# # Tail of the last expert: earlier final-gain tiles and residual seeding, transposes moved to other PSUM banks, row-split weight loads, a smaller first output store

A Trainium2 kernel in Tile, reviewed for correctness before it was run.

## The reference

~~~python
import math
import jax, jax.numpy as jnp
from jax import lax
import numpy as np
D_MODEL = 1024
BATCH = 1
SEQ = 512
DEPTH = 1
N_HEADS = 8
HEAD_DIM = D_MODEL // (2 * N_HEADS)
ATTN_WIDTH = N_HEADS * 2 * HEAD_DIM
ROT_DIM = HEAD_DIM // 4
ROPE_THETA = 500000.0
Q_BLOCK = 128
POOL_WINDOWS = (2, 4, 8, 16)
N_POOL_GROUPS = len(POOL_WINDOWS)
POOL_WIDTH = D_MODEL
POOL_GROUP_DIM = POOL_WIDTH // N_POOL_GROUPS
IN_COLS = POOL_WIDTH + 3 * ATTN_WIDTH + 2 * D_MODEL
N_EXPERTS = 16
EC_CAPACITY_FACTOR = 2
D_FF = ((8 * D_MODEL // 3 + 255) // 256) * 256
RMS_EPS = 1e-6
POS_OFFSET_MAX = 1024
kernel_name = "hybrid_pool_diffattn_ec_moe_encoder"
def rms_norm(x, g):
    xf = x.astype(jnp.float32)
    y = xf * lax.rsqrt(jnp.mean(xf * xf, axis=-1, keepdims=True) + RMS_EPS)
    return y.astype(x.dtype) * g
def pool_mixer(u, w_mix, scale):
    B, S, _ = u.shape
    ug = u.reshape(B, S, N_POOL_GROUPS, POOL_GROUP_DIM)
    cs = jnp.cumsum(ug.astype(jnp.float32), axis=1)
    cs = jnp.pad(cs, ((0, 0), (1, 0), (0, 0), (0, 0)))
    t = jnp.arange(S)
    outs = []
    for g, w in enumerate(POOL_WINDOWS):
        lo = jnp.clip(t - w // 2, 0, S)
        hi = jnp.clip(t + w // 2, 0, S)
        csg = cs[:, :, g]
        win = jnp.take(csg, hi, axis=1) - jnp.take(csg, lo, axis=1)
        cnt = (hi - lo).astype(jnp.float32)[None, :, None]
        pooled = (win / cnt).astype(u.dtype) - ug[:, :, g]
        outs.append(jnp.einsum('bsc,cd->bsd', pooled, w_mix[g]))
    return jnp.concatenate(outs, axis=-1) * scale
def rotary(x, pos):
    half = ROT_DIM // 2
    inv = ROPE_THETA ** (-jnp.arange(half, dtype=jnp.float32) * 2.0 / ROT_DIM)
    ang = pos.astype(jnp.float32)[..., None] * inv
    cos = jnp.cos(ang)[:, :, None, None, :]
    sin = jnp.sin(ang)[:, :, None, None, :]
    x1 = x[..., :half].astype(jnp.float32)
    x2 = x[..., half:ROT_DIM].astype(jnp.float32)
    r = jnp.concatenate([x1 * cos - x2 * sin, x2 * cos + x1 * sin], axis=-1).astype(x.dtype)
    return jnp.concatenate([r, x[..., ROT_DIM:]], axis=-1)
def diff_attention(q, k, v, lam):
    B, S = q.shape[:2]
    nb = S // Q_BLOCK
    qb = q.reshape(B, nb, Q_BLOCK, N_HEADS, 2, HEAD_DIM).transpose(1, 0, 2, 3, 4, 5)
    scale = HEAD_DIM ** -0.5
    def one_block(qblk):
        s = jnp.einsum('bqhmd,bkhmd->bhmqk', qblk, k, preferred_element_type=jnp.float32) * scale
        p = jax.nn.softmax(s, axis=-1)
        a = p[:, :, 0] - lam * p[:, :, 1]
        return jnp.einsum('bhqk,bkhe->bqhe', a.astype(v.dtype), v)
    o = lax.map(one_block, qb)
    return o.transpose(1, 0, 2, 3, 4).reshape(B, S, N_HEADS, 2 * HEAD_DIM)
def expert_choice_ffn(h, w_router, w_gate, w_up, w_down):
    B, S, D = h.shape
    cap = EC_CAPACITY_FACTOR * S // N_EXPERTS
    logits = jnp.einsum('bsd,de->bse', h, w_router, preferred_element_type=jnp.float32)
    aff = jax.nn.softmax(logits, axis=-1)
    vals, idx = lax.top_k(aff.transpose(0, 2, 1), cap)
    xs = jax.vmap(lambda hb, ib: hb[ib])(h, idx.reshape(B, -1)).reshape(B, N_EXPERTS, cap, D)
    g = jnp.einsum('becd,edf->becf', xs, w_gate)
    u = jnp.einsum('becd,edf->becf', xs, w_up)
    y = jnp.einsum('becf,efd->becd', jax.nn.silu(g) * u, w_down) * vals[..., None].astype(h.dtype)
    flat = (jnp.arange(B)[:, None, None] * S + idx).reshape(-1)
    out = jax.ops.segment_sum(y.reshape(-1, D), flat, num_segments=B * S)
    return out.reshape(B, S, D)
def setup_inputs(seed: int = 0) -> dict:
    key = jax.random.key(seed)
    ks = jax.random.split(key, 24)
    f32 = jnp.float32
    nrm = lambda k, shape, fan_in: jax.random.normal(k, shape, f32) * (fan_in ** -0.5)
    x = jax.random.normal(ks[0], (BATCH, SEQ, D_MODEL), f32)
    offsets = jax.random.randint(ks[1], (BATCH, 1), 0, POS_OFFSET_MAX, dtype=jnp.int32)
    positions = offsets + jnp.arange(SEQ, dtype=jnp.int32)[None, :]
    return {
        "x": x,
        "positions": positions,
        "g_mix": 1.0 + 0.02 * jax.random.normal(ks[2], (DEPTH, D_MODEL), f32),
        "w_in": nrm(ks[3], (DEPTH, D_MODEL, IN_COLS), D_MODEL),
        "w_pool_mix": nrm(ks[4], (DEPTH, N_POOL_GROUPS, POOL_GROUP_DIM, POOL_GROUP_DIM), POOL_GROUP_DIM),
        "pool_scale": 1.0 + 0.02 * jax.random.normal(ks[5], (DEPTH, POOL_WIDTH), f32),
        "w_pool_out": nrm(ks[6], (DEPTH, POOL_WIDTH, D_MODEL), POOL_WIDTH),
        "lam_q1": 0.1 * jax.random.normal(ks[7], (DEPTH, HEAD_DIM), f32),
        "lam_k1": 0.1 * jax.random.normal(ks[8], (DEPTH, HEAD_DIM), f32),
        "lam_q2": 0.1 * jax.random.normal(ks[9], (DEPTH, HEAD_DIM), f32),
        "lam_k2": 0.1 * jax.random.normal(ks[10], (DEPTH, HEAD_DIM), f32),
        "g_subln": 1.0 + 0.02 * jax.random.normal(ks[11], (DEPTH, 2 * HEAD_DIM), f32),
        "w_attn_out": nrm(ks[12], (DEPTH, ATTN_WIDTH, D_MODEL), ATTN_WIDTH),
        "w_out": nrm(ks[13], (DEPTH, D_MODEL, D_MODEL), D_MODEL),
        "g_ffn": 1.0 + 0.02 * jax.random.normal(ks[14], (DEPTH, D_MODEL), f32),
        "w_router": nrm(ks[15], (DEPTH, D_MODEL, N_EXPERTS), D_MODEL),
        "w_gate": nrm(ks[16], (DEPTH, N_EXPERTS, D_MODEL, D_FF), D_MODEL),
        "w_up": nrm(ks[17], (DEPTH, N_EXPERTS, D_MODEL, D_FF), D_MODEL),
        "w_down": nrm(ks[18], (DEPTH, N_EXPERTS, D_FF, D_MODEL), D_FF),
        "g_final": 1.0 + 0.02 * jax.random.normal(ks[19], (D_MODEL,), f32),
    }
def reference(x, positions, g_mix, w_in, w_pool_mix, pool_scale, w_pool_out, lam_q1, lam_k1,
              lam_q2, lam_k2, g_subln, w_attn_out, w_out, g_ffn, w_router, w_gate, w_up, w_down,
              g_final):
    B, S, _ = x.shape
    c_q = POOL_WIDTH
    c_k = c_q + ATTN_WIDTH
    c_v = c_k + ATTN_WIDTH
    c_gp = c_v + ATTN_WIDTH
    c_ga = c_gp + D_MODEL
    for l in range(DEPTH):
        lam_init = 0.8 - 0.6 * math.exp(-0.3 * l)
        h = rms_norm(x, g_mix[l])
        z = jnp.einsum('bsd,dc->bsc', h, w_in[l])
        u_pool = z[..., :c_q]
        q = z[..., c_q:c_k].reshape(B, S, N_HEADS, 2, HEAD_DIM)
        k = z[..., c_k:c_v].reshape(B, S, N_HEADS, 2, HEAD_DIM)
        v = z[..., c_v:c_gp].reshape(B, S, N_HEADS, 2 * HEAD_DIM)
        gate_pool = jax.nn.sigmoid(z[..., c_gp:c_ga])
        gate_attn = jax.nn.sigmoid(z[..., c_ga:])
        y_pool = jnp.einsum('bsc,cd->bsd', pool_mixer(u_pool, w_pool_mix[l], pool_scale[l]), w_pool_out[l])
        q = rotary(q, positions)
        k = rotary(k, positions)
        lam = (jnp.exp(jnp.sum(lam_q1[l].astype(jnp.float32) * lam_k1[l].astype(jnp.float32)))
               - jnp.exp(jnp.sum(lam_q2[l].astype(jnp.float32) * lam_k2[l].astype(jnp.float32)))
               + lam_init)
        o = diff_attention(q, k, v, lam)
        o = rms_norm(o, g_subln[l]) * (1.0 - lam_init)
        y_attn = jnp.einsum('bsc,cd->bsd', o.reshape(B, S, ATTN_WIDTH), w_attn_out[l])
        merged = gate_pool * y_pool + gate_attn * y_attn
        x = x + jnp.einsum('bsd,de->bse', merged, w_out[l])
        x = x + expert_choice_ffn(rms_norm(x, g_ffn[l]), w_router[l], w_gate[l], w_up[l], w_down[l])
    return rms_norm(x, g_final)
_drawn_inputs = setup_inputs
def setup_inputs(seed=0):
    import zlib
    import numpy as np
    out = dict(_drawn_inputs(seed))
    spreads = {}
    factors = {'g_mix': 2.764,
     'pool_scale': 4.224,
     'lam_k1': 3.179,
     'lam_q2': 6.756,
     'lam_k2': 8.0,
     'g_subln': 4.671,
     'g_ffn': 4.361,
     'g_final': 2.831}
    for name, (base, spread) in spreads.items():
        noise = np.random.default_rng([zlib.crc32(name.encode()), seed]).standard_normal(out[name].shape)
        drawn = base * np.exp(spread * noise) if base else spread * noise
        out[name] = __import__('jax').numpy.asarray(drawn.astype(out[name].dtype))
    for name, factor in factors.items():
        out[name] = (out[name] * factor).astype(out[name].dtype)
    return out
~~~

## The kernel before

This version passed the check below.

Parts that the change does not touch are left out, as marked.

~~~python
import math
from contextlib import ExitStack
import numpy as np
import concourse.bass as bass
import concourse.tile as tile
from concourse import mybir
from concourse.masks import make_identity
F32 = mybir.dt.float32
F32R = mybir.dt.float32r
I32 = mybir.dt.int32
AF = mybir.ActivationFunctionType
ALU = mybir.AluOpType
AX = mybir.AxisListType
PSUM = bass.MemoryType.PSUM
P = 128
S = 512
D = 1024
KT = D // P
NTT = S // P
NH = 8
HD = 64
F = 2816
FH = F // 2
NF = F // P
NFH = NF // 2
NE = 16
CAP = 64
EPS = 1e-6
ROT = 16
LAM_INIT = 0.8 - 0.6 * math.exp(-0.3 * 0)
WINDOWS = (2, 4, 8, 16)
CHUNKS = ((0, 512), (512, 512), (1024, 384))
TWO_PI = 2.0 * math.pi
C1 = 6.28125
C2 = TWO_PI - C1
MAGIC = 1.5 * 2.0 ** 23
PAD = 8
NRAW = 4
CFG = {'wu': 'GVGG',
# ... lines 40 to 50 left out
 'wv0': 'G',
 'qL': 'G',
 'ropeS': 'V',
 'radd': 'V',
 'e1': 'A',
 'mixL': 'V',
 'order': 1,
 'ga': ((), (), (), (), (), (), (0, 1), (2, 3, 4)),
 'pool': (2, 2, 2, 1, 1, 0, 0, 0),
 'fills': (1, 0.3, 2, 0.5, 2.5, 1.5, 2, 1, 0.5),
 'tabs': 1}
NS1, NS2 = 4, 3
F2 = 2 * F
EDGE = 8
LOW = 2048
DOWN = 4
Q = 256
NQ = D // Q
PARTS = (((0, 512), (512, 256)), ((768, 512), (1280, 128)))
KS = ([[(0, 3)], [(3, 3)], [(6, 2)]], [[(0, 4)], [(4, 2), (6, 2)]])
JS = ([(0, 3), (3, 4), (7, 4)], [(0, 6), (6, 5)], [(0, 6), (6, 5)], [(0, 4), (4, 4), (8, 2), (10, 1)])
def down_rows(b):
    lo, hi = 11 * b, 11 * (b + 1)
    out = []
    while lo < hi:
        if lo % 2 or hi - lo == 1:
            out.append((lo // 2, lo % 2))
            lo += 1
        else:
            out.append((lo // 2, None))
            lo += 2
    return out
def block_kernel(tc, a, out):
    nc = tc.nc
    V, A, G, T, SP = nc.vector, nc.scalar, nc.gpsimd, nc.tensor, nc.sync
    ctx = ExitStack()
    def pool(name, bufs=1, **kw):
        return tc.tile_pool(name=name, bufs=bufs, reuse_waits="tile", **kw)
# ... lines 89 to 91 left out
    ident = cst.tile([P, P], F32, name="ident")
    cv = cst.tile([P, 16], F32, name="cv")
    gv = cst.tile([P, 2, KT], F32, name="gv")
    invf, sgn2, ones1 = cv[:, 0:1], cv[:, 1:2], cv[:, 2:3]
    neghalf, halfpi = cv[:, 3:7], cv[:, 7:8]
    def rsqrt(dst, src, tmp, n):
        V.tensor_scalar(tmp, src, 1.0 / n, EPS, op0=ALU.mult, op1=ALU.add)
        G.tensor_tensor(dst, tmp, neghalf[:, 0:dst.shape[-1]], op=ALU.pow)
    def split(dst_h, dst_l, src, eng=None, scale=1.0):
        A.activation(dst_h, src, AF.Copy, scale=scale)
        if isinstance(scale, float):
            (eng or V).tensor_tensor(dst_l, src, dst_h.bitcast(F32), op=ALU.subtract)
        else:
            V.scalar_tensor_tensor(dst_l, src, scale, dst_h.bitcast(F32), op0=ALU.mult, op1=ALU.subtract)
    def mm3(ps, lh, ll, rh, rl, first, last):
        T.matmul(ps, lh, rh, start=first, stop=False)
        T.matmul(ps, lh, rl, start=False, stop=False)
        T.matmul(ps, ll, rh, start=False, stop=last)
    edge_r = ctx.enter_context(pool("edge_r", side="right"))
    edge_r.tile([P, EDGE], F32, name="edge")
# ... lines 112 to 115 left out
    psA_cm = tc.tile_pool(name="psA", bufs=2, space=PSUM, reuse_waits="tile")
    psA = psA_cm.__enter__()
    hT = p1.tile([P, 2, KT, S], F32R, name="hT")
    Ct = p1.tile([P, S], F32, name="Ct")
    St = p1.tile([P, S], F32, name="St")
    rbc = p1.tile([P, S], F32, name="rbc")
    rn = p1.tile([P, NTT], F32, name="rn")
    nlam = p1.tile([P, 1], F32, name="nlam")
    psc = p1.tile([P, KT], F32, name="psc")
    gs = p1.tile([P, 1], F32, name="gs")
    msum = p1.tile([P, KT, S], F32, name="msum")
    def bank(tag):
        return psA.tile([P, S], F32, name=tag, tag=tag)
# ... lines 129 to 135 left out
    def load_next():
        src, n, eng = queue[len(loaded)]
        hl = pair_tile()
        for c0 in range(0, n, S):
            c = slice(c0, c0 + S)
            raw = wraw[nraw[0] % NRAW]
            nraw[0] += 1
            SP.dma_start(raw, src[:, c])
            split(hl[:, 0, c], hl[:, 1, c], raw, eng=eng)
        loaded.append(hl)
    taken = [0]
    def weights(ahead=2):
# ... lines 148 to 151 left out
        return loaded[i]
    def add_w(src, n=D, eng=None):
        queue.append((src, n, eng))
    def acc_k(ps, w, xh, xl):
        for k in range(KT):
# ... lines 157 to 161 left out
    ENG = {"V": V, "G": G}
# ... lines 163 to 167 left out
    GROUPS = (3, 2, 1, 0)
# ... lines 169 to 178 left out
    def plan(h):
        qk_ = [("q", h + 1), ("k", h + 1)] if h + 1 < NH else []
        v_ = [("v", (h + 1) // 2)] if h % 2 == 1 and h + 1 < NH else []
        n0 = sum(CFG["pool"][:h])
        p_ = [("pool", n0 + i) for i in range(CFG["pool"][h])]
# ... lines 184 to 187 left out
    for h in range(NH):
        for kind, i in plan(h):
# ... lines 190 to 196 left out
            elif kind == "pool":
                add_w(a["w_c"][24 + i], eng=cfg("wg"))
                add_w(a["w_pool_out"][i], eng=cfg("wp"))
            else:
                add_w(a["w_c"][32 + i], eng=cfg("wga"))
    for d in range(KT):
# ... lines 203 to 208 left out
    def mo_tile(key):
        mo[key] = p1.tile([P, 2, S], F32R, name="mo", bufs=10)
        return mo[key]
    with pool("st", side="right") as st:
        first = []
        wraw += [wp.tile([P, S], F32, name=f"wraw{i}") for i in range(NRAW)]
        whl += [wp.tile([P, 2, D], F32R, name=f"whl{i}") for i in range(3)]
# ... lines 216 to 221 left out
        def part_w(i, c0, c1):
            raw, hl = first[i]
            c = slice(c0, c1)
            r = raw[c0 // S][:, c0 % S:c0 % S + c1 - c0]
            SP.dma_start(r, queue[i][0][:, c])
            split(hl[:, 0, c], hl[:, 1, c], r)
        def load_x(k):
            xk = st.tile([P, S], F32, name="xk", bufs=5)
            SP.dma_start(xk, a["xT"][k])
            split(hT[:, 0, k], hT[:, 1, k], xk, scale=gv[:, 0, k:k + 1])
        SP.dma_start(gv[:, 0], a["g_mix"])
        part_w(0, 0, P)
        load_x(0)
# ... lines 235 to 241 left out
        for k in range(4, KT):
            load_x(k)
        SP.dma_start(cv, a["consts"])
        load_next()
        sc0 = psA.tile([P, 2, S], F32, name="sc")
# ... lines 247 to 250 left out
        ss = st.tile([P, NTT], F32, name="ss")
        sst = st.tile([P, NTT], F32, name="sst")
        xns = []
        for t in range(NTT):
            xn = st.tile([P, D], F32, name="xn", bufs=4)
            SP.dma_start(xn, a["x"][t])
            xns.append(xn)
        make_identity(nc, ident)
        for t in range(NTT):
            junk = st.tile([P, D], F32, name="junk", bufs=1)
# ... lines 261 to 263 left out
        for t in range(NTT):
            T.transpose(pr[:, cols(t)], rn[:, t:t + 1].to_broadcast([P, P]), ident)
        A.copy(rbc, pr)
        pl_cm = pool("pl", side="right")
        pl = pl_cm.__enter__()
        bd = pl.tile([P, 4, 2, PAD], F32, name="bd")
        SP.dma_start(bd, a["border"])
        SP.dma_start(psc, a["pool_scale"])
        V.tensor_scalar(psc, psc, 0.5, None, op0=ALU.mult)
        pooled = {}
        def windows(g, sc):
            w = WINDOWS[g]
            pooled[g] = pl.tile([P, 2, 2, S], F32R, name="pooled", bufs=2)
            n = S + 2 * PAD
            for j in range(2):
                u = pl.tile([P, n], F32, name="u", bufs=2)
                V.memset(u[:, 0:PAD], 0.0)
                V.memset(u[:, S + PAD:], 0.0)
                V.tensor_tensor(u[:, PAD:S + PAD], sc[:, j], rbc, op=ALU.mult)
                cur, lo, hi, d = u, 0, n, 0
                while (1 << d) < w:
                    nx = pl.tile([P, n], F32, name="sw", bufs=2)
                    if d == 0:
                        V.tensor_tensor(nx[:, 1:n], cur[:, 0:n - 1], cur[:, 1:n], op=ALU.add)
                        lo = 1
                    else:
                        q = 1 << (d - 1)
                        V.tensor_tensor(nx[:, lo + q:hi - q], cur[:, lo:hi - 2 * q], cur[:, lo + 2 * q:hi],
                                        op=ALU.add)
                        lo, hi = lo + q, hi - q
                    cur = nx
                    d += 1
                for b, o in ((0, PAD), (1, S)):
                    V.tensor_tensor(cur[:, o:o + PAD], cur[:, o:o + PAD], bd[:, g, b], op=ALU.mult)
                pq = pl.tile([P, S], F32, name="pq", bufs=2)
# ... lines 299 to 301 left out
        def mix(g):
            wm = weights()
            for c in range(2):
# ... lines 305 to 308 left out
                mt = mo_tile(("mix", 2 * g + c))
                split(mt[:, 0], mt[:, 1], ps, scale=psc[:, 2 * g + c:2 * g + c + 1])
        def tables():
            SP.dma_start(gs, a["g_subln"])
            V.tensor_scalar(gs, gs, (1.0 - LAM_INIT) * 0.5, None, op0=ALU.mult)
            lv = st.tile([P, 4, HD], F32, name="lv")
            for i, n in enumerate(("lam_q1", "lam_k1", "lam_q2", "lam_k2")):
                SP.dma_start(lv[:, i], a[n].to_broadcast([P, HD]))
            lj = st.tile([P, 2, HD], F32, name="lj")
            ls = st.tile([P, 2], F32, name="ls")
# ... lines 319 to 321 left out
            le = st.tile([P, 2], F32, name="le")
            pi, ang, nt, sh, ch = (st.tile([P, S], F32, name="xk", bufs=5) for _ in range(5))
            pi = pi.bitcast(I32)
            SP.dma_start(pi, a["positions"].to_broadcast([P, S]))
            V.tensor_copy(ang, pi)
            V.tensor_scalar(ang, ang, invf, None, op0=ALU.mult)
            V.tensor_scalar(nt, ang, 1.0 / TWO_PI, MAGIC, op0=ALU.mult, op1=ALU.add)
            V.tensor_scalar(nt, nt, -MAGIC, None, op0=ALU.add)
            V.scalar_tensor_tensor(ang, nt, -C1, ang, op0=ALU.mult, op1=ALU.add)
            V.scalar_tensor_tensor(ang, nt, -C2, ang, op0=ALU.mult, op1=ALU.add)
            A.activation(sh, ang, AF.Sin, scale=0.5)
            V.scalar_tensor_tensor(ang, ang, -1.0, ang, op0=ALU.mult, op1=ALU.max)
            A.activation(ch, ang, AF.Sin, scale=-0.5, bias=halfpi)
            A.activation(le, ls, AF.Exp)
            V.scalar_tensor_tensor(nlam, le[:, 1:2], -LAM_INIT, le[:, 0:1], op0=ALU.add, op1=ALU.subtract)
# ... lines 337 to 342 left out
        for g in GROUPS[1:]:
            sc = psA.tile([P, 2, S], F32, name="sc")
            for j in range(2):
                run(hmul(sc[:, j], weights()))
            windows(g, sc)
            mix(g + 1)
            if g == CFG["tabs"]:
                tables()
        MASK = list(range(8, 16)) + list(range(8)) + list(range(16, 32))
        at_cm = pool("at", side="right")
        scq = psA.tile([P, 2, S], F32, name="sc")
# ... lines 354 to 358 left out
    def rope(ps, kind):
        shf = at.tile([P, S], F32, name="tmp", bufs=2)
        V.stream_shuffle(shf, ps, MASK)
        t1 = at.tile([P, S], F32, name="tmp", bufs=2)
# ... lines 363 to 366 left out
        if kind == "q":
            qx = at.tile([P, 2, S], F32R, name="qx", bufs=2)
            lt = at.tile([P, S], F32R, name="lt", bufs=1)
# ... lines 370 to 374 left out
        hk = at.tile([P, S], F32R, name="hk", bufs=2)
        ky = at.tile([P, 2, S], F32R, name="ky", bufs=2)
# ... lines 377 to 382 left out
    def task(kind, i):
# ... lines 384 to 388 left out
        elif kind == "v":
            ws = (weights(1), weights(1))
            vt = vts[i] = at.tile([P, 2, NTT, 256], F32R, name="vt", bufs=2)
# ... lines 392 to 400 left out
        elif kind in ("pool", "ga"):
# ... lines 402 to 404 left out
            z = p1.tile([P, S], F32, name="gz", bufs=5)
# ... lines 406 to 414 left out
    UNITS = {"q": 4, "k": 4, "v": 8, "pool": 8, "ga": 4}
# ... lines 416 to 421 left out
    def scores(h, qt):
        qx, (hk, ky) = qk["q", h], qk["k", h]
        sc = psA.tile([P, 2, S], F32, name="sc")
# ... lines 425 to 429 left out
        sm = at.tile([P, 8], F32, name="sm", bufs=4)
        V.tensor_reduce(sm[:, 0:2], sc, axis=AX.X, op=ALU.max)
        V.tensor_scalar(sm[:, 2:4], sm[:, 0:2], -0.125, None, op0=ALU.mult)
        e = at.tile([P, 2, S], F32, name="e", bufs=2)
# ... lines 434 to 436 left out
        V.reciprocal(sm[:, 6:8], sm[:, 4:6])
        V.tensor_scalar(sm[:, 7:8], sm[:, 7:8], nlam, None, op0=ALU.mult)
        if CFG["e1"] == "A":
            A.activation(e[:, 1], e[:, 1], AF.Copy, scale=sm[:, 7:8])
        else:
            V.tensor_scalar(e[:, 1], e[:, 1], sm[:, 7:8], None, op0=ALU.mult)
        V.scalar_tensor_tensor(e[:, 0], e[:, 0], sm[:, 6:7], e[:, 1], op0=ALU.mult, op1=ALU.add)
        return e
    def transposes(e, aT, qq):
        tp = bank("at")
        for c in range(NTT):
            T.transpose(tp[:, cols(c)], e[:, 0, cols(c)], ident)
        split(aT[:, 0, :, cols(qq)], aT[:, 1, :, cols(qq)], tp.rearrange("p (c q) -> p c q", c=NTT))
    def values(h, aT, o, hf):
        vt = vts[h // 2]
        po = bank("at")
        for c in range(NTT):
            vs = cols(h % 2)
            mm3(po[:, :256], vt[:, 0, c, vs], vt[:, 1, c, vs], aT[:, 0, c], aT[:, 1, c], c == 0, c == NTT - 1)
        A.copy(o[:, cols(hf, 256)], po[:, :256])
    def subln_stats(o):
        o2 = at.tile([P, S], F32, name="tmp", bufs=2)
        A.activation(o2, o, AF.Square)
        pst = bank("at")
        for t in range(NTT):
            T.matmul(pst[:, t:t + 1], o2[:, cols(t)], ones1, start=True, stop=True)
        rs = at.tile([P, 2, NTT], F32, name="rs", bufs=2)
        rsqrt(rs[:, 0], pst[:, 0:NTT], rs[:, 1], P)
        return rs
    def subln(h, o, rs):
        pr = bank("at")
        for t in range(NTT):
            T.transpose(pr[:, cols(t)], rs[:, 0, t:t + 1].to_broadcast([P, P]), ident)
        V.scalar_tensor_tensor(o, o, gs, pr, op0=ALU.mult, op1=ALU.mult)
        ot = mo_tile(("o", h))
        split(ot[:, 0], ot[:, 1], o)
    prev = None
    for h in range(NH):
        tasks = plan(h)
# ... lines 476 to 485 left out
        o = at.tile([P, S], F32, name="o", bufs=2)
        aTs = [at.tile([P, 2, NTT, 256], F32R, name="aT", bufs=2) for _ in range(2)]
# ... lines 488 to 513 left out
    subln(*prev, rs)
    at_cm.__exit__(None, None, None)
    mg_cm = pool("mg", side="right")
    mgp = mg_cm.__enter__()
    mlow_cm = pool("mlow", side="right")
    mlow = mlow_cm.__enter__()
    late = [mlow.tile([P, 2, S], F32R, name=f"m{d}") for d in (KT - 2, KT - 1)]
    mlow.tile([P, LOW], F32, name="below")
    mg = []
    for d in range(KT):
# ... lines 524 to 526 left out
        t1 = mgp.tile([P, S], F32, name="mt", bufs=2)
        V.scalar_tensor_tensor(t1, gz[d], 1.0, ps, op0=ALU.add, op1=ALU.mult)
        V.tensor_tensor(t1, t1, msum[:, d], op=ALU.add)
        m = late[d - KT + 2] if d >= KT - 2 else mgp.tile([P, 2, S], F32R, name=f"m{d}")
        split(m[:, 0], m[:, 1], t1)
        mg.append(m)
        if d < 3:
            run(task("ga", 5 + d))
    psA_cm.__exit__(None, None, None)
    p1_cm.__exit__(None, None, None)
    po_ = ctx.enter_context(pool("post"))
    x1 = po_.tile([P, NTT, D], F32, name="x1")
    ax = po_.tile([P, F2], F32, name="ax")
    acc = ax[:, :NTT * D].rearrange("p (t d) -> p t d", t=NTT)
    hT2 = ax[:, NTT * D:NTT * D + NFH * P].rearrange("p (j q) -> p j q", j=NFH)
    tie = po_.tile([P, P], F32, name="tie")
    slots = po_.tile([P, 2 * CAP], F32, name="slots")
    wr = po_.tile([P, KT, NE], F32, name="wr")
    aff = po_.tile([P, NTT, NE], F32, name="aff")
    rf = po_.tile([P, NTT], F32, name="rf")
    for t in range(NTT):
        SP.dma_start(acc[:, t], a["x"][t])
    SP.dma_start(tie, a["tie"])
    SP.dma_start(slots, a["slots"])
    SP.dma_start(wr, a["w_router"])
    SP.dma_start(gv[:, 1], a["g_ffn"])
    V.tensor_tensor(wr, wr, gv[:, 1].unsqueeze(2).to_broadcast([P, KT, NE]), op=ALU.mult)
    po_.tile([P, EDGE], F32, name="edge")
    gfr = po_.tile([P, P], F32, name="gfr")
    SP.dma_start(gfr[0:KT], a["g_final"])
    s1 = ctx.enter_context(pool("s1"))
    psM = ctx.enter_context(tc.tile_pool(name="psM", bufs=1, space=PSUM, reuse_waits="tile"))
    def gu():
        return psM.tile([P, S], F32, name="gu", bufs=6)
    def mx():
        return psM.tile([P, S], F32, name="mx", bufs=2)
    rw = ctx.enter_context(pool("rw"))
    def act_tile():
        return rw.tile([P, FH], F32, name="act")
    rk0 = rw.tile([P, NTT, 5], F32, name="rk0")
    pb0 = rw.tile([P, S], F32, name="pb0")
    cmp_ = rw.tile([P, S], F32, name="cmp")
    turn = [0]
    def scratch(n):
        turn[0] = (turn[0] + 1) % 4 if n <= P else 0
        return cmp_[:, turn[0] * P:turn[0] * P + n]
    def count(dst, src, thr, op):
        V.tensor_scalar(scratch(src.shape[-1]), src, thr, None, op0=op, op1=ALU.add, accum_out=dst)
    def ties(dst, src, thr):
        V.scalar_tensor_tensor(scratch(P), src, thr, tie, op0=ALU.is_equal, op1=ALU.mult, accum_out=dst)
    def col(e, t):
        return aff[:, t, e:e + 1]
    def warm(*widths):
        for n in widths:
            tc.keep_in_program_order(T.matmul(gu()[:, :n], ident, x1[:, 0, :n], start=True, stop=True))
    def router(t):
        sm = rw.tile([P, 8], F32, name="smr", bufs=2)
        A.activation(acc[:, t], x1[:, t], AF.Square, accum_out=sm[:, 0:1])
        rsqrt(rf[:, t:t + 1], sm[:, 0:1], sm[:, 1:2], D)
        xt = (act_tile()[:, :D].rearrange("p (k t) -> p k t", k=KT) if t % 2 else hT2)
        for hf in range(2):
            pt = gu()
            for j in range(4):
                T.transpose(pt[:, cols(j)], x1[:, t, cols(4 * hf + j)], ident)
            if t == NTT - 1 and hf == 0:
                warm(256)
            (A.copy if hf == 0 else V.tensor_copy)(xt[:, 4 * hf:4 * hf + 4], pt.rearrange("p (k t) -> p k t", k=4))
        if t == NTT - 1:
            spread0(t - 1)
        pl_ = gu()
        for k in range(KT):
            T.matmul(pl_[:, :NE], xt[:, k], wr[:, k], start=(k == 0), stop=(k == KT - 1))
        if t == NTT - 1:
            warm(384, 384)
        V.tensor_reduce(sm[:, 2:3], pl_[:, :NE], axis=AX.X, op=ALU.max)
        V.scalar_tensor_tensor(sm[:, 3:4], sm[:, 2:3], -1.0, rf[:, t:t + 1], op0=ALU.mult, op1=ALU.mult)
        ex = rw.tile([P, NE], F32, name="ex", bufs=2)
        A.activation(ex, pl_[:, :NE], AF.Exp, bias=sm[:, 3:4], scale=rf[:, t:t + 1], accum_out=sm[:, 4:5])
        V.reciprocal(sm[:, 5:6], sm[:, 4:5])
        V.tensor_scalar(aff[:, t], ex, sm[:, 5:6], None, op0=ALU.mult)
    def spread0(t):
        pb = gu()
        T.transpose(pb[:, :P], col(0, t).to_broadcast([P, P]), ident)
        A.copy(pb0[:, cols(t)], pb[:, :P])
    def rank0(t):
        for i in range(t):
            count(rk0[:, i, t:t + 1], pb0[:, cols(t)], col(0, i), ALU.is_gt)
            count(rk0[:, t, i:i + 1], pb0[:, cols(i)], col(0, t), ALU.is_ge)
        count(rk0[:, t, t:t + 1], pb0[:, cols(t)], col(0, t), ALU.is_gt)
        ties(rk0[:, t, 4:5], pb0[:, cols(t)], col(0, t))
    pw = [[gu() if t < 3 else mx() for _ in range(2)] for t in range(NTT)]
    def out_proj(t, k, w, n):
        mm3(pw[t][n], mg[k][:, 0, cols(t)], mg[k][:, 1, cols(t)], w[:, 0, cols(n, S)], w[:, 1, cols(n, S)],
# ... lines 620 to 626 left out
    for t in range(NTT):
# ... lines 628 to 632 left out
        for n in range(2):
            out_proj(t, KT - 2, w6, n)
            out_proj(t, KT - 1, w7, n)
            V.tensor_tensor(x1[:, t, cols(n, S)], pw[t][n], acc[:, t, cols(n, S)], op=ALU.add)
    router(NTT - 1)
    rank0(NTT - 2)
    spread0(NTT - 1)
    rank0(NTT - 1)
    warm(512, 512, 384)
    mlow_cm.__exit__(None, None, None)
    mg_cm.__exit__(None, None, None)
    wp_cm.__exit__(None, None, None)
    s2 = ctx.enter_context(pool("s2", side="right"))
    mw = ctx.enter_context(pool("mw", side="right"))
    def rank(e):
        pb = mx()
        for t in range(NTT):
            T.transpose(pb[:, cols(t)], col(e, t).to_broadcast([P, P]), ident)
        rk = mw.tile([P, NTT, 5], F32, name="rk", bufs=2)
        V.memset(rk, 0.0)
# ... lines 653 to 658 left out
    def route(e, rk):
        r = mw.tile([P, NTT], F32, name="r", bufs=2)
        V.tensor_reduce(r, rk, axis=AX.X, op=ALU.add)
        gm = mw.tile([P, NTT, CAP], F32, name="gm", bufs=1)
        for t in range(NTT):
            V.tensor_scalar(gm[:, t], slots[:, :CAP], r[:, t:t + 1], rf[:, t:t + 1],
                            op0=ALU.is_equal, op1=ALU.mult)
        px = mx()
        for t in range(NTT):
            for n in range(2):
                T.matmul(px[cols(n, CAP)], gm[:, t], x1[:, t, cols(n, S)], start=(t == 0), stop=(t == NTT - 1))
        xg = mw.tile([P, S], F32, name="y", bufs=2)
        A.copy(xg, px)
        pt = mx()
        for j in range(4):
            T.transpose(pt[:, cols(j)], xg[:, cols(j)], ident)
        xs = mw.tile([P, KT, CAP], F32, name="xs", bufs=1)
        pt = pt.rearrange("p (j n s) -> p n j s", j=4, n=2)
        for n in range(2):
            hs = slice(4 * n, 4 * n + 4)
            V.tensor_tensor(xs[:, hs], pt[:, n], gv[:, 1, hs].unsqueeze(2).to_broadcast([P, 4, CAP]), op=ALU.mult)
        ga = mw.tile([P, NTT, 2 * CAP], F32, name="ga", bufs=1)
        for t in range(NTT):
            V.tensor_scalar(ga[:, t], slots, r[:, t:t + 1], col(e, t), op0=ALU.is_equal, op1=ALU.mult)
        return xs, ga
    def route_v(ga):
        pv = mx()
        for t in range(NTT):
            T.transpose(pv[:, cols(t)], ga[:, t], ident)
        vv = mw.tile([P, S], F32, name="vv", bufs=2)
        V.tensor_copy(vv, pv)
        return vv
    ring = [s1.tile([P, F2], F32, name=f"sl{i}") for i in range(NS1)]
    ring += [s2.tile([P, F2], F32, name=f"sl{i}") for i in range(NS1, NS1 + NS2)]
    nslot = [0]
    def slot():
        i = nslot[0]
        nslot[0] += 1
        if i == len(ring):
            return ax
        return ring[(i - (i > len(ring))) % len(ring)]
    def colpair(ps, n, lhsT, r0, r1, first, last):
        T.matmul(ps[0:CAP, :n], lhsT, r0, start=first, stop=last)
        T.matmul(ps[CAP:, :n], lhsT, r1, start=first, stop=last)
    def silu(act, ps_g, ps_u, chunks):
        for i, (c0, n) in enumerate(chunks):
            A.activation(act[:, c0:c0 + n], ps_g[i][:, :n], AF.Silu)
            V.tensor_tensor(act[:, c0:c0 + n], act[:, c0:c0 + n], ps_u[i][:, :n], op=ALU.mult)
    def turn_act(act, hT2, lo, hi):
        for j0 in range(lo, hi, 4):
            n = min(4, hi - j0)
            pt = mx()
            for j in range(n):
                T.transpose(pt[:, cols(j)], act[:, cols(j0 + j)], ident)
            A.copy(hT2[:, j0:j0 + n], pt[:, :n * P].rearrange("p (j q) -> p j q", j=n))
    cur = route(0, rk0)
    for e in range(NE - 1):
        xs, ga = cur
        proj = []
        for wname in ("w_gate", "w_up"):
            ps = [gu() for _ in CHUNKS]
            for k2 in range(KT // 2):
                wd = slot()
                SP.dma_start(wd, a[wname][e, k2])
                for j in range(2):
                    k, w = 2 * k2 + j, wd[:, j * F:(j + 1) * F]
                    for i, (c0, n) in enumerate(CHUNKS):
                        colpair(ps[i], n, xs[:, k], w[:, c0:c0 + n], w[:, FH + c0:FH + c0 + n],
                                k == 0, k == KT - 1)
            proj.append(ps)
            if wname == "w_gate":
                rk = rank(e + 1)
                vv = route_v(ga)
        cur = route(e + 1, rk)
        act = act_tile()
        silu(act, proj[0], proj[1], CHUNKS)
        turn_act(act, hT2, 0, NFH)
        pd = mx()
        for b in range(DOWN):
            w = slot()
            for p in range(2) if e == 0 else ():
                SP.dma_start(w[:, cols(p, F)], a["w_down"][e, b][:, cols(p, F)])
            if e:
                SP.dma_start(w, a["w_down"][e, b])
            o = 0
            for f, q in down_rows(b):
                half, ft = divmod(f, NFH)
                r = slice(0, S) if q is None else cols(q, 256)
                n = r.stop - r.start
                lhsT = hT2[:, ft, cols(half, CAP)]
                first, last = f == 0, f == NF - 1
                T.matmul(pd[0:CAP, r], lhsT, w[:, o:o + n], start=first, stop=last)
                T.matmul(pd[CAP:, r], lhsT, w[:, o + n:o + 2 * n], start=first, stop=last)
                o += 2 * n
        y = mw.tile([P, S], F32, name="y", bufs=2)
        A.copy(y, pd)
        for t in range(NTT):
            for n in range(2):
                pc = mx()
                r = cols(n, CAP)
                T.matmul(pc, vv[r, cols(t)], y[r], start=True, stop=True)
                c = cols(n, S)
                V.tensor_tensor(acc[:, t, c], (x1 if e == 0 else acc)[:, t, c], pc, op=ALU.add)
    flat = [0]
    def fetch(dst):
        n = dst.shape[-1]
        SP.dma_start(dst, a["w_end"][flat[0]:flat[0] + P * n].rearrange("(p n) -> p n", p=P))
        flat[0] += P * n
    def last_proj(part):
        chunks, ps = PARTS[part], [gu() for _ in PARTS[part]]
        c00, m = chunks[0][0], sum(n for _, n in chunks)
        for group in KS[part]:
            wd = slot()
            o = 0
            for k0, nk in group:
                fetch(wd[:, o:o + 2 * nk * m])
                for k in range(k0, k0 + nk):
                    for i, (c0, n) in enumerate(chunks):
                        r = o + c0 - c00
                        colpair(ps[i], n, xs[:, k], wd[:, r:r + n], wd[:, r + m:r + m + n], k == 0, k == KT - 1)
                    o += 2 * m
        return ps
    xs, ga = cur
    act = act_tile()
    cl = slice(D - Q, D)
    gf = (pb0, cmp_)
    fs = mw.tile([P, 8, NTT], F32, name="fs")
    hot = mw.tile([P, S], F32R, name="hot", tag="ga")
    def down(c, pd, w, i, o):
        j0, nj = JS[c][i]
        fetch(w[:, o:o + 2 * nj * Q])
        for j in range(j0, j0 + nj):
            for h in range(2):
                T.matmul(pd[cols(h, CAP), :Q], hT2[:, j, cols(h, CAP)], w[:, o:o + Q],
                         start=(j == 0), stop=(j == NFH - 1))
                o += Q
        return o
    def parts(pd):
        yh, yl = (mw.tile([P, Q], F32R, name=n) for n in ("yh", "yl"))
        A.activation(yh, pd[:, :Q], AF.Copy, scale=val)
        V.scalar_tensor_tensor(yl, pd[:, :Q], val, yh.bitcast(F32), op0=ALU.mult, op1=ALU.subtract)
        return yh, yl
    def scatter(c, y):
        r = cols(c, Q)
        for p in range(2):
            pc = gu()
            ts = slice(2 * p, 2 * p + 2)
            for i in range(2):
                for k in range(2):
                    T.matmul(pc[:, cols(i, Q)], hot[:, cols(2 * p + i)], y[k], start=(k == 0), stop=(k == 1))
            V.tensor_tensor(acc[:, ts, r], acc[:, ts, r], pc.rearrange("p (t c) -> p t c", t=2), op=ALU.add)
            for t in range(2 * p, 2 * p + 2):
                A.activation(x1[:, t, r], acc[:, t, r], AF.Square, accum_out=fs[:, c, t:t + 1])
                V.tensor_tensor(acc[:, t, r], acc[:, t, r], gf[c // 2][:, cols(c % 2, Q)], op=ALU.mult)
    with tc.manual_schedule(engines={e_.engine for e_ in (T, A, V, G)}):
        pg = last_proj(0)
        vv = route_v(ga)
        val = fs[:, 7, 0:1]
        V.tensor_reduce(val, vv, axis=AX.X, op=ALU.add)
        V.tensor_scalar(hot, vv, 0.0, None, op0=ALU.is_gt)
        pu = last_proj(0)
        silu(act, pg, pu, PARTS[0])
        pg = last_proj(1)
        turn_act(act, hT2, 0, 6)
        for n in range(2):
            pf = mx()
            for j in range(4):
                k = 4 * n + j
                T.matmul(pf[:, cols(j)], ident[0:KT, k:k + 1].to_broadcast([KT, P]), gfr[0:KT], start=True, stop=True)
            V.tensor_scalar(gf[n], pf, math.sqrt(D), None, op0=ALU.mult)
        fin = [gu(), gu(), mx(), mx()]
        for t in range(NTT):
            T.matmul(fin[t][:, :Q], ident, acc[:, t, cl], start=True, stop=False)
        pu = last_proj(1)
        silu(act, pg, pu, PARTS[1])
        pds = [gu() for _ in range(2)]
        y = None
        for c in range(NQ):
            w = slot()
            o = down(c, pds[c % 2], w, 0, 0)
            if c == 0:
                for j0, n in ((6, 4), (10, 1)):
                    pt = gu()
                    for j in range(n):
                        T.transpose(pt[:, cols(j)], act[:, cols(j0 + j)], ident)
                    A.copy(hT2[:, j0:j0 + n], pt[:, :n * P].rearrange("p (j q) -> p j q", j=n))
            else:
                scatter(c - 1, y)
            for i in range(1, len(JS[c])):
                o = down(c, pds[c % 2], w, i, o)
            if c < NQ - 1:
                y = parts(pds[c % 2])
        V.tensor_tensor(fs[:, 4], fs[:, 0], fs[:, 1], op=ALU.add)
        V.scalar_tensor_tensor(fs[:, 4], fs[:, 4], D * EPS, fs[:, 2], op0=ALU.add, op1=ALU.add)
        y = mw.tile([P, S], F32, name="y", bufs=2)[:, :Q]
        A.copy(y, pds[(NQ - 1) % 2][:, :Q])
        for t in range(NTT):
            T.matmul(fin[t][:, :Q], vv[:, cols(t)], y, start=False, stop=True)
            A.activation(x1[:, t, cl], fin[t][:, :Q], AF.Square, accum_out=fs[:, 3, t:t + 1])
        def sc(t):
            return fs[:, 6, t:t + 1]
        def power(t):
            V.tensor_tensor(fs[:, 5, t:t + 1], fs[:, 4, t:t + 1], fs[:, 3, t:t + 1], op=ALU.add)
            G.tensor_tensor(sc(t), fs[:, 5, t:t + 1], neghalf[:, 0:1], op=ALU.pow)
        def front(t):
            if t % 2:
                A.activation(acc[:, t, :D - Q], acc[:, t, :D - Q], AF.Copy, scale=sc(t))
            else:
                V.tensor_scalar(acc[:, t, :D - Q], acc[:, t, :D - Q], sc(t), None, op0=ALU.mult)
        def back(t):
            V.scalar_tensor_tensor(acc[:, t, cl], fin[t][:, :Q], sc(t), gf[1][:, Q:], op0=ALU.mult, op1=ALU.mult)
        power(0)
        power(1)
        front(0)
        SP.dma_start(out[0, :, :D - Q], acc[:, 0, :D - Q])
        front(1)
        power(2)
        back(0)
        SP.dma_start(out[0, :, cl], acc[:, 0, cl])
        power(3)
        back(1)
        SP.dma_start(out[1], acc[:, 1])
        front(2)
        front(3)
        back(2)
        SP.dma_start(out[2], acc[:, 2])
        back(3)
        SP.dma_start(out[3], acc[:, 3])
    ctx.close()
def _shape_constants():
    p = np.arange(P)
    d = p % HD
    half = ROT // 2
    inv = 500000.0 ** (-np.arange(half) * 2.0 / ROT)
    cv = np.zeros((P, 16), np.float32)
    cv[:, 0] = np.where(d < ROT, inv[d % half], 0)
    cv[:, 1] = np.where(d < half, -2.0, np.where(d < ROT, 2.0, 0.0))
    cv[:, 2] = 1.0
    cv[:, 3:7] = -0.5
    cv[:, 7] = math.pi / 2
    t = np.arange(S)
    border = np.ones((4, 2, PAD), np.float32)
    for g, w in enumerate(WINDOWS):
        cnt = np.clip(t + w // 2, 0, S) - np.clip(t - w // 2, 0, S)
        r = np.float32(w) / cnt.astype(np.float32)
        border[g, 0], border[g, 1] = r[:PAD], r[S - PAD:]
    border = np.broadcast_to(border, (P,) + border.shape).copy()
    tie = (p[None, :] < p[:, None]).astype(np.float32)
    slots = np.broadcast_to(np.concatenate([np.arange(CAP)] * 2).astype(np.float32), (P, 2 * CAP)).copy()
    return {"consts": cv, "border": border, "tie": tie, "slots": slots}
def down_blocks(w):
    w = w.reshape(-1, NF, P, 2, 2, 256)
    rows = []
    for b in range(DOWN):
        for f, q in down_rows(b):
            r = w[:, f] if q is None else w[:, f, :, :, q:q + 1]
            rows.append(r.reshape(r.shape[0], P, -1))
    return np.concatenate(rows, axis=2).reshape(-1, P, DOWN, F2).transpose(0, 2, 1, 3)
def end_blocks(gate, up, down):
    out = []
    for chunks, groups in zip(PARTS, KS):
        c0, m = chunks[0][0], sum(n for _, n in chunks)
        for w in (gate, up):
            w = w.reshape(KT, P, 2, FH)[..., c0:c0 + m].transpose(1, 0, 2, 3)
            out += [w[:, k0:k0 + nk] for group in groups for k0, nk in group]
    w = down.reshape(2, NFH, P, NQ, Q).transpose(3, 2, 1, 0, 4)
    out += [w[c][:, j0:j0 + nj] for c in range(NQ) for j0, nj in JS[c]]
    return np.concatenate([o.reshape(-1) for o in out])
def _layout(i):
# ... lines 928 to 934 left out
    def pairs(w):
        w = w.reshape(NE, KT // 2, 2, P, F)[:NE - 1]
        return w.transpose(0, 1, 3, 2, 4).reshape(NE - 1, KT // 2, P, F2)
    return {
        "x": x.reshape(NTT, P, D),
# ... lines 940 to 954 left out
        "g_ffn": pk(i["g_ffn"]),
        "w_router": i["w_router"].reshape(KT, P, NE).transpose(1, 0, 2),
        "w_gate": pairs(i["w_gate"]),
        "w_up": pairs(i["w_up"]),
        "w_down": down_blocks(i["w_down"].reshape(NE, NF, P, D)[:NE - 1]),
        "w_end": end_blocks(*(i[n].reshape(NE, -1)[NE - 1] for n in ("w_gate", "w_up", "w_down"))),
        "g_final": i["g_final"].reshape(KT, P),
    }
def kernel(**inputs):
# ... lines 964 to 966 left out
    ins.update(_shape_constants())
    nc = _bacc.Bacc("TRN2", target_bir_lowering=False, num_devices=1, dynamic_dma_scratch_size=2048)
    arrays, aps = {}, {}
    for name, v in ins.items():
        v = np.ascontiguousarray(v)
        arrays[f"in_{name}_dram"] = v
        aps[name] = nc.dram_tensor(f"in_{name}_dram", v.shape, mybir.dt.from_np(v.dtype), kind="ExternalInput").ap()
    out = nc.dram_tensor("out_0_dram", (NTT, P, D), F32, kind="ExternalOutput").ap()
# ... lines 975 to 979 left out
~~~

## The change

The change shortens the end of the kernel, where the last expert and the final norm run in a hand-ordered section. The broadcast of the final gain into `pb0` and `cmp_` moves into the trip for expert 14, and the residual is seeded into the four `fin` banks as soon as `route_v` has freed its bank. The activation transposes then use the `gu` banks through one helper, `turn`. The last quarter of the down weights is fetched in row pieces, and the first output tile is scaled in smaller parts, with a smaller first store, so that its store starts sooner.

~~~diff
--- before.py
+++ after.py
@@ -65,8 +65,9 @@
 LOW = 2048
 DOWN = 4
 Q = 256
 NQ = D // Q
+ROWS = (8, 8, 112)
 PARTS = (((0, 512), (512, 256)), ((768, 512), (1280, 128)))
 KS = ([[(0, 3)], [(3, 3)], [(6, 2)]], [[(0, 4)], [(4, 2), (6, 2)]])
 JS = ([(0, 3), (3, 4), (7, 4)], [(0, 6), (6, 5)], [(0, 6), (6, 5)], [(0, 4), (4, 4), (8, 2), (10, 1)])
 def down_rows(b):
@@ -710,8 +711,9 @@
             pt = mx()
             for j in range(n):
                 T.transpose(pt[:, cols(j)], act[:, cols(j0 + j)], ident)
             A.copy(hT2[:, j0:j0 + n], pt[:, :n * P].rearrange("p (j q) -> p j q", j=n))
+    gf = (pb0, cmp_)
     cur = route(0, rk0)
     for e in range(NE - 1):
         xs, ga = cur
         proj = []
@@ -729,8 +731,16 @@
             if wname == "w_gate":
                 rk = rank(e + 1)
                 vv = route_v(ga)
         cur = route(e + 1, rk)
+        if e == NE - 2:
+            for n in range(2):
+                pf = mx()
+                for j in range(4):
+                    k = 4 * n + j
+                    T.matmul(pf[:, cols(j)], ident[0:KT, k:k + 1].to_broadcast([KT, P]), gfr[0:KT],
+                             start=True, stop=True)
+                V.tensor_scalar(gf[n], pf, math.sqrt(D), None, op0=ALU.mult)
         act = act_tile()
         silu(act, proj[0], proj[1], CHUNKS)
         turn_act(act, hT2, 0, NFH)
         pd = mx()
@@ -759,11 +769,15 @@
                 T.matmul(pc, vv[r, cols(t)], y[r], start=True, stop=True)
                 c = cols(n, S)
                 V.tensor_tensor(acc[:, t, c], (x1 if e == 0 else acc)[:, t, c], pc, op=ALU.add)
     flat = [0]
-    def fetch(dst):
+    def fetch(dst, rows=(P,)):
         n = dst.shape[-1]
-        SP.dma_start(dst, a["w_end"][flat[0]:flat[0] + P * n].rearrange("(p n) -> p n", p=P))
+        src = a["w_end"][flat[0]:flat[0] + P * n].rearrange("(p n) -> p n", p=P)
+        r0 = 0
+        for r in rows:
+            SP.dma_start(dst[r0:r0 + r], src[r0:r0 + r])
+            r0 += r
         flat[0] += P * n
     def last_proj(part):
         chunks, ps = PARTS[part], [gu() for _ in PARTS[part]]
         c00, m = chunks[0][0], sum(n for _, n in chunks)
@@ -780,14 +794,18 @@
         return ps
     xs, ga = cur
     act = act_tile()
     cl = slice(D - Q, D)
-    gf = (pb0, cmp_)
     fs = mw.tile([P, 8, NTT], F32, name="fs")
     hot = mw.tile([P, S], F32R, name="hot", tag="ga")
+    def turn(j0, n):
+        pt = gu()
+        for j in range(n):
+            T.transpose(pt[:, cols(j)], act[:, cols(j0 + j)], ident)
+        A.copy(hT2[:, j0:j0 + n], pt[:, :n * P].rearrange("p (j q) -> p j q", j=n))
     def down(c, pd, w, i, o):
         j0, nj = JS[c][i]
-        fetch(w[:, o:o + 2 * nj * Q])
+        fetch(w[:, o:o + 2 * nj * Q], ROWS if c == NQ - 1 else (P,))
         for j in range(j0, j0 + nj):
             for h in range(2):
                 T.matmul(pd[cols(h, CAP), :Q], hT2[:, j, cols(h, CAP)], w[:, o:o + Q],
                          start=(j == 0), stop=(j == NFH - 1))
@@ -812,37 +830,29 @@
                 V.tensor_tensor(acc[:, t, r], acc[:, t, r], gf[c // 2][:, cols(c % 2, Q)], op=ALU.mult)
     with tc.manual_schedule(engines={e_.engine for e_ in (T, A, V, G)}):
         pg = last_proj(0)
         vv = route_v(ga)
+        fin = [gu(), gu(), mx(), mx()]
+        for t in range(NTT):
+            T.matmul(fin[t][:, :Q], ident, acc[:, t, cl], start=True, stop=False)
         val = fs[:, 7, 0:1]
         V.tensor_reduce(val, vv, axis=AX.X, op=ALU.add)
         V.tensor_scalar(hot, vv, 0.0, None, op0=ALU.is_gt)
         pu = last_proj(0)
         silu(act, pg, pu, PARTS[0])
         pg = last_proj(1)
-        turn_act(act, hT2, 0, 6)
-        for n in range(2):
-            pf = mx()
-            for j in range(4):
-                k = 4 * n + j
-                T.matmul(pf[:, cols(j)], ident[0:KT, k:k + 1].to_broadcast([KT, P]), gfr[0:KT], start=True, stop=True)
-            V.tensor_scalar(gf[n], pf, math.sqrt(D), None, op0=ALU.mult)
-        fin = [gu(), gu(), mx(), mx()]
-        for t in range(NTT):
-            T.matmul(fin[t][:, :Q], ident, acc[:, t, cl], start=True, stop=False)
+        turn(0, 4)
+        turn(4, 2)
         pu = last_proj(1)
         silu(act, pg, pu, PARTS[1])
         pds = [gu() for _ in range(2)]
         y = None
         for c in range(NQ):
             w = slot()
             o = down(c, pds[c % 2], w, 0, 0)
             if c == 0:
-                for j0, n in ((6, 4), (10, 1)):
-                    pt = gu()
-                    for j in range(n):
-                        T.transpose(pt[:, cols(j)], act[:, cols(j0 + j)], ident)
-                    A.copy(hT2[:, j0:j0 + n], pt[:, :n * P].rearrange("p (j q) -> p j q", j=n))
+                turn(6, 4)
+                turn(10, 1)
             else:
                 scatter(c - 1, y)
             for i in range(1, len(JS[c])):
                 o = down(c, pds[c % 2], w, i, o)
@@ -859,23 +869,24 @@
             return fs[:, 6, t:t + 1]
         def power(t):
             V.tensor_tensor(fs[:, 5, t:t + 1], fs[:, 4, t:t + 1], fs[:, 3, t:t + 1], op=ALU.add)
             G.tensor_tensor(sc(t), fs[:, 5, t:t + 1], neghalf[:, 0:1], op=ALU.pow)
-        def front(t):
+        def front(t, lo=0, hi=D - Q):
             if t % 2:
-                A.activation(acc[:, t, :D - Q], acc[:, t, :D - Q], AF.Copy, scale=sc(t))
+                A.activation(acc[:, t, lo:hi], acc[:, t, lo:hi], AF.Copy, scale=sc(t))
             else:
-                V.tensor_scalar(acc[:, t, :D - Q], acc[:, t, :D - Q], sc(t), None, op0=ALU.mult)
+                V.tensor_scalar(acc[:, t, lo:hi], acc[:, t, lo:hi], sc(t), None, op0=ALU.mult)
         def back(t):
             V.scalar_tensor_tensor(acc[:, t, cl], fin[t][:, :Q], sc(t), gf[1][:, Q:], op0=ALU.mult, op1=ALU.mult)
         power(0)
         power(1)
-        front(0)
-        SP.dma_start(out[0, :, :D - Q], acc[:, 0, :D - Q])
+        front(0, 0, Q)
+        SP.dma_start(out[0, :, :Q], acc[:, 0, :Q])
+        front(0, Q)
         front(1)
         power(2)
         back(0)
-        SP.dma_start(out[0, :, cl], acc[:, 0, cl])
+        SP.dma_start(out[0, :, Q:], acc[:, 0, Q:])
         power(3)
         back(1)
         SP.dma_start(out[1], acc[:, 1])
         front(2)
~~~

## The check

The check is the build for the chip, then a run in the instruction-level simulator with its race detector on. The run must end, and the outputs must be finite and agree with the reference within bounds. The ways it can end:

A. it passes
B. a data race: two accesses to the same memory (SBUF, PSUM or DRAM) that nothing orders, a PSUM bank conflict among them
C. a semaphore race: a wait that different increments can meet, or an increment or clear that is not ordered with a wait and can change what the wait sees
D. deadlock or hang: instructions wait on each other for ever, whether the build finds the cycle, the simulator stops, or the run times out
E. NaN or inf turns up in an output or on the way
F. wrong values: finite, but they differ from the reference by more than the check allows
G. a read of memory that was never written or still holds another tile's data, or an access out of bounds
H. the build refuses the kernel: no space, an operand or instruction that the hardware rules do not allow, or a check of the builder such as low-precision accumulation
I. the chip stops the program with an error

## The review, before the run

**PSUM slots in the ordered section (highest risk).** `psM` has six `gu` and two `mx` banks.
- `fin = [gu(), gu(), mx(), mx()]` now comes right after `route_v`. From there to the end it holds both `mx` banks and two `gu` banks.
- Any later `mx()` would deadlock. The candidates were `turn_act(act, hT2, 0, 6)` and the two `pf` tiles. The first became `turn(0, 4)` and `turn(4, 2)` on `gu`; the second moved into the expert loop. `silu`, `down`, `parts`, `scatter` and the ending use no `mx`.
- `fin[2]` and `fin[3]` need the bank of `pv`. `V.tensor_copy(vv, pv)` frees it and depends on nothing later.

**`gu` count in program order.**
- The first gate projection takes 2, `fin` 2 and the first up projection 2, which makes 6.
- The second gate projection waits for the first `silu`, which already has both inputs.
- After that `silu`, `fin` 2 plus the second gate 2 leave 2 for the two `turn` calls. Their `A.copy` frees those 2 for the second up projection.
- `pds[0]` waits for the second `silu`. Later `fin` 2, `pds` 2 and two `pc` tiles fit in 6.
- No T instruction waits on A or V work that is queued behind it.

**Early seeding of `fin`.** It reads `acc[:, t, cl]`, columns 768 to 1023. The last earlier writer is expert 14's `V.tensor_tensor(acc[:, t, c], ...)`, a tracked dependency. `scatter(c - 1, y)` runs only for quarters 0 to 2, so the seed is complete. The group stays open with `stop=False`. The Trainium skill's PSUM page says a starting matmul clears written bits over its own bank and quadrants, and each `fin` tile owns its bank. The closing matmul therefore adds onto the seed.

**Early gain tiles.** `gf = (pb0, cmp_)` overwrites ranking scratch.
- `pb0` is read only by `rank0`.
- `cmp_` is last used by `rank(e + 1)` at `e = 14`, issued in the `w_gate` pass before the new block. No `rank` call follows.
- The write-after-write on `cmp_` is tracked. `gfr[0:KT]` and `ident` were loaded long before.
- The two `pf` tiles are drained by V before the later `mx` users need their slots.

**Name reuse.** `def turn(j0, n)` rebinds `turn = [0]`, which `scratch` captures. A `scratch` call after that point would fail during the build. Only `count` and `ties` call it, through ranking, and all ranking precedes the rebinding. This is safe, though fragile.

**Row-split fetch.** 8 + 8 + 112 = 128, so destination and source rows match, and `flat[0] += P * n` still advances once. The packed order is unchanged. The pieces are disjoint in partitions, and the matmul on `w[:, o:o + Q]` depends on all three. The Trainium skill's DMA page warns that transfers over different engine counts do not finish in issue order. The generated waits must therefore cover each piece, as they already must beside the eight-row `gfr` load. This place deserves the least trust.

**Transposes.** `turn(0,4)`, `turn(4,2)`, `turn(6,4)` and `turn(10,1)` cover tiles 0 to 10 once. The first two need columns 0 to 767, exactly `PARTS[0]`. `down` for quarter 0 starts with tiles 0 to 2, already turned.

**Output.** `front(0, 0, Q)` covers 0:256, `front(0, Q)` covers 256:768 and `back(0)` covers 768:1024. The second store, `acc[:, 0, Q:]`, follows both of its writers. The first store reads a range that nothing writes afterwards. `front(1)` to `front(3)` keep the old range through the defaults.

**Space and numerics.** No tile is added. The arithmetic and the accumulation order are the same as before.

Chances: A 0.88, B 0.02, C 0.02, D 0.03, E 0.005, F 0.015, G 0.01, H 0.015, I 0.005.
Forecast: A

## The result

The version passed the check. It also gave the right result on a Trainium2 chip.

## An earlier try

An earlier version of this change deadlocked:

~~~text
DeadlockException: Deadlock detected!
Tile mx_8726 (needed by I-8727, InstMatmult from kernel.py::710) is waiting for a slot of tag 'mx' (without tag= or offset=, a tile's tag is its name) of pool 'psM' (bufs=2); all of that tag's slots are held by mx_8681, mx_8682.
If the tiles on a line above must be live at the same time, raise bufs= for their tag or give some of them another tag.
  line 986, in kernel: with tile.TileContext(nc) as tc:
~~~

From that version to this one:

~~~diff
--- before.py
+++ after.py
@@ -696,26 +696,18 @@
         i = nslot[0]
         nslot[0] += 1
         if i == len(ring):
             return ax
         return ring[(i - (i > len(ring))) % len(ring)]
     def colpair(ps, n, lhsT, r0, r1, first, last):
         T.matmul(ps[0:CAP, :n], lhsT, r0, start=first, stop=last)
         T.matmul(ps[CAP:, :n], lhsT, r1, start=first, stop=last)
     def silu(act, ps_g, ps_u, chunks):
-        if e == NE - 2:
-            for n in range(2):
-                pf = mx()
-                for j in range(4):
-                    k = 4 * n + j
-                    T.matmul(pf[:, cols(j)], ident[0:KT, k:k + 1].to_broadcast([KT, P]), gfr[0:KT],
-                             start=True, stop=True)
-                V.tensor_scalar(gf[n], pf, math.sqrt(D), None, op0=ALU.mult)
         for i, (c0, n) in enumerate(chunks):
             A.activation(act[:, c0:c0 + n], ps_g[i][:, :n], AF.Silu)
             V.tensor_tensor(act[:, c0:c0 + n], act[:, c0:c0 + n], ps_u[i][:, :n], op=ALU.mult)
     def turn_act(act, hT2, lo, hi):
         for j0 in range(lo, hi, 4):
             n = min(4, hi - j0)
             pt = mx()
             for j in range(n):
                 T.transpose(pt[:, cols(j)], act[:, cols(j0 + j)], ident)
@@ -734,18 +726,26 @@
                     k, w = 2 * k2 + j, wd[:, j * F:(j + 1) * F]
                     for i, (c0, n) in enumerate(CHUNKS):
                         colpair(ps[i], n, xs[:, k], w[:, c0:c0 + n], w[:, FH + c0:FH + c0 + n],
                                 k == 0, k == KT - 1)
             proj.append(ps)
             if wname == "w_gate":
                 rk = rank(e + 1)
                 vv = route_v(ga)
         cur = route(e + 1, rk)
+        if e == NE - 2:
+            for n in range(2):
+                pf = mx()
+                for j in range(4):
+                    k = 4 * n + j
+                    T.matmul(pf[:, cols(j)], ident[0:KT, k:k + 1].to_broadcast([KT, P]), gfr[0:KT],
+                             start=True, stop=True)
+                V.tensor_scalar(gf[n], pf, math.sqrt(D), None, op0=ALU.mult)
         act = act_tile()
         silu(act, proj[0], proj[1], CHUNKS)
         turn_act(act, hT2, 0, NFH)
         pd = mx()
         for b in range(DOWN):
             w = slot()
             for p in range(2) if e == 0 else ():
                 SP.dma_start(w[:, cols(p, F)], a["w_down"][e, b][:, cols(p, F)])
             if e:
~~~

## Which parts matter

Each of these was run through the same check:

- the change without its part at lines 816 to 831 (from `val = fs[:, 7, 0:1]`) of the kernel before: passed the check
- the change without its part at lines 872 to 877 (from `front(0)`) of the kernel before: passed the check

## Why

**The two `mx` banks.** `psM` gives `mx` two slots. `fin = [gu(), gu(), mx(), mx()]` takes both right after `vv = route_v(ga)`. It keeps them until the closing `T.matmul(fin[t][:, :Q], vv[:, cols(t)], y, start=False, stop=True)` and the reads in `back`. The version holds because no `mx()` follows `fin` in code order: the transposes go through `turn`, which uses `gu()`, and the gain tiles are built in the trip for expert 14.

The earlier try shows the slip. It had the same `fin` line, but the gain block sat inside `silu` under `if e == NE - 2`. `e` is the loop variable of the enclosing function, and Python keeps its last value, 14, after `for e in range(NE - 1)`. The guard was therefore still true when `silu(act, pg, pu, PARTS[0])` ran for expert 15.

In code order the holder comes first: `fin[2]` and `fin[3]`. The waiter comes after it: the `pf` tile in that `silu` call. Line 710 of that version counts out to the `T.matmul(pf[:, cols(j)], ...` line.

The numbers fit, if tiles and instructions share one counter:
- After `mx_8682` come 4 seed matmuls, 2 V instructions, 2 `gu` tiles, 3 loads and 32 `colpair` matmuls, 43 in all, which ends at 8725.
- The next number is `mx_8726`, so the waiter is the first `pf` of the first `silu` call after `fin`.

`fin` is released only by work that follows that call in T's fixed order, so neither could move. Moving the block into the loop body removed the stale guard, and the deadlock went with it.

**`gu` slots.** The first gate projection, `fin` and the first up projection hold 2 + 2 + 2 = 6. Later gate tiles wait for `silu`, whose inputs come earlier in T's order. Then `fin` 2, the second gate 2 and the two `turn` tiles make 6, and each `A.copy` in `turn` frees a slot for the second up projection. One more two-bank holder across this stretch would not fit (not run).

**The early seed.** The seed reads columns 768 to 1023 of `acc`. The only later writers of those columns are the `back` calls, because `scatter` covers quarters 0 to 2. The version without the part at lines 816 to 831 seeds late and also builds the gain tiles a second time. It passed, so early seeding is not needed for correctness and the repeated gain build does no harm.

**The gain in scratch.** `gf = (pb0, cmp_)` is safe because `rank(e + 1)` for expert 15 is issued in the `w_gate` pass, before the new block of that trip. Had the block stood under `e == NE - 3`, the next ranking would have written its scratch over `cmp_`, which is `gf[1]`, and output columns in the range 512 to 1023 would be wrong (not run).

**Row-split loads.** `ROWS` sums to 128, and `flat[0] += P * n` advances once per call. The matmuls read all 128 rows and so depend on all three pieces. A sum below 128 would leave rows with the data of an earlier load into that slot (not run).

**Output.** Scaling covers 0:256, 256:768 and 768:1024, and each store follows the writers of its range. The version without the part at lines 872 to 877 passed too, so the rest does not need the smaller first store.

**Not settled.** No run isolates the row split, the `turn` helper or the place of the gain block within the loop body. Nothing shown says whether the change is faster.

## On a chip

The version also gave the right result on a Trainium2 chip, and nothing shown says how often it was run there. By the Trainium skill's DMA page (DMA: Bandwidth & Descriptors), transfers split over different numbers of engines need not complete in issue order, so the 8-, 8- and 112-row pieces rely on the generated waits under timings that a simulator pass does not exhaust.

## The review in hindsight

The forecast was right. The deciding step was the sentence "Any later `mx()` would deadlock", followed by a check of every candidate after `fin`. The earlier try failed by exactly that mechanism: both `mx` slots were held by `fin`, and a `pf` tile was requested after it.

The review also looked at names captured by closures, where `def turn(j0, n)` rebinds `turn = [0]`. That is the same kind of Python late binding that kept `e` at 14 in the earlier try. In this version no helper called after the loop tests `e`, so the review had nothing to report there.

It gave the least trust to the row-split fetch. No run isolates that part. The earlier try shows that the slot order around `fin` leaves no room for one more `mx()`, and the review had ranked it first in its order of risk.

## What to carry to other kernels

When a tile that is held to the end is allocated earlier, list every later request for the same tag in code order, including requests inside helper functions, and count the slots at each. A condition on a loop variable inside a helper keeps the variable's last value after the loop, so check the helper's calls beyond the loop as well. When tiles are built in borrowed scratch, check that the scratch's last user is issued before the build.
